# A change to a kernel

A Trainium2 kernel in Tile. Each change is traced through the code before it is run; then its result is given, and at the end why.

## The inputs

From the reference program:

~~~python
D_MODEL = 1024
BATCH = 1
SEQ = 1024
DEPTH = 1
PLE_DIM = 256
N_BRANCH = 4
BRANCH_W = D_MODEL // N_BRANCH
N_IN_BLOCKS = 10
CONV_A_WIDTH = 3
ATT_HEADS = 4
ATT_HEAD_DIM = BRANCH_W // ATT_HEADS
DSW_GROUPS = ((128, 1), (512, 4), (2048, 16))
SGU_CHUNK = 128
SGU_GROUPS = 4
CONF_KERNEL = 31
FFN_HIDDEN = -(-8 * D_MODEL // (3 * 256)) * 256
EPS = 1e-6
kernel_name = 'hybrid_parallel_gated_mixers'
_first_inputs = setup_inputs
_narrow_inputs = setup_inputs
~~~

The reference program's inputs, by name, type and shape:

~~~text
x: float32 [1, 1024, 1024]
p: float32 [1, 1, 1024, 256]
g_mix: float32 [1, 1024]
w_in: float32 [1, 1024, 2560]
conv_a: float32 [1, 3, 256]
sgu_ln_g: float32 [1, 256]
sgu_ln_b: float32 [1, 256]
sgu_w: float32 [1, 4, 128, 128]
sgu_b: float32 [1, 4, 128]
conf_dw: float32 [1, 31, 256]
conf_ln_g: float32 [1, 256]
conf_ln_b: float32 [1, 256]
w_branch: float32 [1, 4, 256, 1024]
w_merge_gate: float32 [1, 4, 1024, 1024]
w_out: float32 [1, 1024, 1024]
g_ffn: float32 [1, 1024]
w_ffn_in: float32 [1, 1024, 5632]
w_ffn_out: float32 [1, 2816, 1024]
g_ple: float32 [1, 1024]
w_ple_gate: float32 [1, 1024, 1024]
w_ple_proj: float32 [1, 256, 1024]
g_final: float32 [1024]
~~~

## The kernel

This version passes the check below.

~~~python
import math
from contextlib import ExitStack
import concourse.bass as bass
import concourse.tile as tile
from concourse import mybir
from concourse._compat import with_exitstack
F32 = mybir.dt.float32
F32R = mybir.dt.float32r
AF = mybir.ActivationFunctionType
ALU = mybir.AluOpType
P = 128
S = 1024
D = 1024
KD = D // P
NB = S // P
HID = 2816
NJ = HID // P
CA = 3
CK = 31
EPS = 1e-6
NEG = 3.0e38
CHUNKS = (2, 4, 4, 4, 4, 4)
V_GMIX, V_GFFN, V_GPLE, V_GFIN = 0, 8, 16, 24
V_CA = 32
V_CK = V_CA + 2 * CA
V_LNG = V_CK + 2 * CK
V_LNB = V_LNG + 2
V_END = V_LNB + 2
@with_exitstack
def mixers_kernel(ctx, tc, xT, pT, vec, mask, sgu_ln, sgu_wT, sgu_b, w_in, w_gate, w_br, w_out,
                  w_fi, w_fo, w_pg, w_pp, outT):
    nc = tc.nc
    const = ctx.enter_context(tc.tile_pool(name="const", bufs=1))
    xp = ctx.enter_context(tc.tile_pool(name="xp", bufs=16))
    wp = ctx.enter_context(tc.tile_pool(name="wp", bufs=2))
    gp = ctx.enter_context(tc.tile_pool(name="gp", bufs=1))
    sm = ctx.enter_context(tc.tile_pool(name="sm", bufs=4))
    psg = ctx.enter_context(tc.tile_pool(name="psg", bufs=3, space=bass.MemoryType.PSUM))
    psa = ctx.enter_context(tc.tile_pool(name="psa", bufs=2, space=bass.MemoryType.PSUM))
    SLOTS = {"T": 5, "sg": 2, "M": 8, "Y0": 4, "Y1": 8, "Y2": 4, "rs": 1}
    def T(name, dt=F32, w=S, tag="T"):
        return gp.tile([P, w], dt, tag=tag, name=name, padded_shape=[P, S], bufs=SLOTS[tag])
    def G(name):
        return psg.tile([P, S], F32, tag="g", name=name)
    def A(name):
        return psa.tile([P, 512], F32, tag="a", name=name)
    vs = const.tile([P, V_END], F32, name="vs")
    nc.sync.dma_start(vs, vec)
    epst = const.tile([P, 1], F32, name="epst")
    nc.vector.memset(epst, EPS)
    onesf = const.tile([P, P], F32, name="onesf")
    nc.vector.memset(onesf, 1.0)
    onesr = const.tile([P, P], F32R, name="onesr")
    nc.vector.tensor_copy(onesr, onesf)
    ident = const.tile([P, P], F32, name="ident")
    nc.gpsimd.affine_select(ident, onesf, pattern=[[-1, P]], compare_op=ALU.is_equal, fill=0.0,
                            base=0, channel_multiplier=1)
    def load_w(name, ap, n=S):
        out = []
        piece = min(n, 512)
        for c in range(0, n, piece):
            raw = wp.tile([P, piece], F32, tag=f"wr{piece}", name=f"{name}r{c}", bufs=2 if piece == 256 else 3)
            nc.sync.dma_start(raw, ap[:, c:c + piece] if len(ap.shape) == 2 else ap)
            hi = wp.tile([P, piece], F32R, tag=f"wh{piece}", name=f"{name}h{c}", bufs=2 if piece == 256 else 3)
            lo = wp.tile([P, piece], F32R, tag=f"wl{piece}", name=f"{name}l{c}", bufs=2 if piece == 256 else 3)
            nc.scalar.copy(hi, raw)
            nc.vector.tensor_sub(lo, raw, hi.bitcast(F32))
            out += [(hi[:, j:j + P], lo[:, j:j + P]) for j in range(0, piece, P)]
        return out
    def mm_k(ps, w, act, first, last, cols=(0, 512)):
        wh, wl = w
        ah, al = act
        n = 512
        for c in cols:
            nc.tensor.matmul(ps[:, c:c + n], wh, ah[:, c:c + n], start=first, stop=False)
        for c in cols:
            nc.tensor.matmul(ps[:, c:c + n], wh, al[:, c:c + n], start=False, stop=False)
        for c in cols:
            nc.tensor.matmul(ps[:, c:c + n], wl, ah[:, c:c + n], start=False, stop=last)
    def gemm(ps, w, acts):
        n = len(acts)
        for k in range(n):
            mm_k(ps, w[k], acts[k], k == 0, k == n - 1)
    class Norm:
        def __init__(self, name, gcol, alloc):
            self.name, self.gcol, self.parts, self.acc, self.alloc = name, gcol, [], None, alloc
        def add(self, k, x):
            g = vs[:, self.gcol + k:self.gcol + k + 1]
            hi, lo = self.alloc(f"{self.name}h{k}", k), self.alloc(f"{self.name}l{k}", k)
            nc.scalar.activation(hi, x, AF.Copy, scale=g)
            nc.vector.scalar_tensor_tensor(lo, x, g, hi.bitcast(F32), ALU.mult, ALU.subtract)
            self.parts.append((hi, lo))
            if self.acc is None:
                self.acc = T(f"{self.name}acc")
                nc.scalar.activation(self.acc, x, AF.Square)
            else:
                sq = T(f"{self.name}sq{k}")
                nc.scalar.activation(sq, x, AF.Square)
                nc.vector.tensor_add(self.acc, self.acc, sq)
        def rstd(self):
            return rsqrt_sum(self.name, self.acc, 1.0 / D, tag="rs")
    def rsqrt_sum(name, acc, scale, w=S, tag="T"):
        hi = T(name + "sh", F32R, w)
        lo = T(name + "sl", F32R, w)
        nc.scalar.copy(hi, acc)
        nc.vector.tensor_sub(lo, acc, hi.bitcast(F32))
        r = T(name + "r", F32, w, tag)
        for c in range(0, w, 512):
            n = min(512, w - c)
            ps = A(name + f"ps{c}")
            nc.tensor.matmul(ps[:, :n], onesr, hi[:, c:c + n], start=True, stop=False)
            nc.tensor.matmul(ps[:, :n], onesr, lo[:, c:c + n], start=False, stop=True)
            nc.scalar.activation(r[:, c:c + n], ps[:, :n], AF.Sqrt, bias=epst, scale=scale)
        nc.vector.reciprocal(r, r)
        return r
    def X(name, k=0):
        return xp.tile([P, S], F32R, tag="x", name=name)
    def Y(name, k):
        return T(name, F32R, S, "Y0" if k < 2 else "Y1" if k < 6 else "Y2")
    n1 = Norm("n1", V_GMIX, X)
    for k in range(KD):
        xt = T(f"x{k}", tag="M")
        nc.sync.dma_start(xt, xT[k * P:(k + 1) * P, :])
        n1.add(k, xt)
    acts = n1.parts
    maskt = T("maskt", tag="M")
    nc.sync.dma_start(maskt, mask)
    def proj_tile(i):
        w = load_w(f"wi{i}", w_in[i])
        ps = G(f"pj{i}")
        gemm(ps, w, acts)
        return ps
    rs = n1.rstd()
    qT, kT, vT = [], [], []
    for ct in range(2):
        for i, lst, nm in ((6 + ct, qT, "q"), (8 + ct, kT, "k")):
            ps = proj_tile(i)
            t = T(f"{nm}{ct}", tag="M")
            if nm == "q":
                nc.vector.scalar_tensor_tensor(t, ps, -(64.0 ** -0.5), rs, ALU.mult, ALU.mult)
            else:
                nc.vector.tensor_mul(t, ps, rs)
            lst.append(t)
    vtok = [T(f"vt{i}", tag="M") for i in range(2)]
    for ct in range(2):
        ps = proj_tile(10 + ct)
        t = T(f"v{ct}")
        nc.vector.tensor_mul(t, ps, rs)
        for half in range(2):
            pa = A(f"vtp{ct}{half}")
            for j in range(4):
                b = half * 4 + j
                nc.tensor.transpose(pa[:, j * P:(j + 1) * P], t[:, b * P:(b + 1) * P], ident)
            nc.scalar.copy(vtok[half].rearrange("p (b c) -> p b c", c=256)[:, :, ct * P:(ct + 1) * P],
                           pa.rearrange("p (b c) -> p b c", c=P))
    yb = [[T(f"yb{ct}{hl}", F32R, S, "Y0") for hl in "hl"] for ct in range(2)]
    prs = [T(f"pr{i}", tag="Y2") for i in range(2)]
    pts = [T(f"pt{i}", tag="Y2") for i in range(2)]
    for b in range(NB):
        L = (b + 1) * P
        osb = sm.tile([P, 256], F32, tag="osb", name=f"osb{b}", bufs=2)
        for h in range(4):
            ct, r0 = h // 2, (h % 2) * 64
            q = qT[ct][r0:r0 + 64, b * P:(b + 1) * P]
            sc = G(f"sc{b}{h}")
            for c in range(0, L, 512):
                n = min(512, L - c)
                nc.tensor.matmul(sc[:, c:c + n], q, kT[ct][r0:r0 + 64, c:c + n], start=True, stop=True)
            pr, pt = prs[h % 2], pts[h % 2]
            nm = sm.tile([P, 1], F32, tag="nm", name=f"nm{b}{h}")
            ls = sm.tile([P, 1], F32, tag="ls", name=f"ls{b}{h}")
            nc.vector.tensor_tensor_reduce(out=pr[:, :L], in0=sc[:, :L], in1=maskt[:, S - L:], scale=1.0,
                                           scalar=NEG, op0=ALU.add, op1=ALU.min, accum_out=nm)
            nc.scalar.activation(pr[:, :L], pr[:, :L], AF.Exp, bias=nm, scale=-1.0, accum_out=ls)
            rl = sm.tile([P, 1], F32, tag="rl", name=f"rl{b}{h}")
            nc.vector.reciprocal(rl, ls)
            for c in range(0, L, 512):
                n = min(512, L - c)
                pa = A(f"ptp{b}{h}{c}")
                for j in range(n // P):
                    nc.tensor.transpose(pa[:, j * P:(j + 1) * P], pr[:, c + j * P:c + (j + 1) * P], ident)
                nc.scalar.copy(pt[:, c:c + n], pa[:, :n])
            po = A(f"po{b}{h}")
            for j in range(b + 1):
                nc.tensor.matmul(po[:, :64], pt[:, j * P:(j + 1) * P],
                                 vtok[j // 4][:, (j % 4) * 256 + h * 64:(j % 4) * 256 + (h + 1) * 64],
                                 start=(j == 0), stop=(j == b))
            nc.vector.tensor_scalar(osb[:, h * 64:(h + 1) * 64], po[:, :64], rl, None, ALU.mult)
        pa = A(f"oT{b}")
        for ct in range(2):
            nc.tensor.transpose(pa[:, ct * P:(ct + 1) * P], osb[:, ct * P:(ct + 1) * P], ident)
        for ct in range(2):
            hi, lo = yb[ct]
            nc.scalar.copy(hi[:, b * P:(b + 1) * P], pa[:, ct * P:(ct + 1) * P])
            nc.vector.tensor_sub(lo[:, b * P:(b + 1) * P], pa[:, ct * P:(ct + 1) * P],
                                 hi[:, b * P:(b + 1) * P].bitcast(F32))
    def parts(name, t, tag):
        if tag == "X":
            hi, lo = X(name + "h"), X(name + "l")
        else:
            hi, lo = T(name + "h", F32R, S, tag), T(name + "l", F32R, S, tag)
        nc.scalar.copy(hi, t)
        nc.vector.tensor_sub(lo, t, hi.bitcast(F32))
        return hi, lo
    def causal_conv(acc, y, col, taps):
        for j in reversed(range(taps)):
            wj = vs[:, col + j:col + j + 1]
            d = taps - 1 - j
            if d == 0:
                nc.vector.tensor_scalar(acc, y, wj, None, ALU.mult)
            else:
                nc.vector.scalar_tensor_tensor(acc[:, d:], y[:, :S - d], wj, acc[:, d:], ALU.mult, ALU.add)
    cv = []
    for ct in range(2):
        ps = proj_tile(18 + ct)
        sg = T(f"cg{ct}")
        nc.vector.tensor_mul(sg, ps, rs)
        nc.scalar.activation(sg, sg, AF.Sigmoid)
        ps = proj_tile(16 + ct)
        y = T(f"cy{ct}", tag="Y1")
        nc.vector.tensor_mul(y, ps, rs)
        nc.vector.tensor_mul(y, y, sg)
        acc = T(f"cacc{ct}", tag="Y1")
        causal_conv(acc, y, V_CK + ct * CK, CK)
        cv.append(acc)
    ya = []
    for ct in range(2):
        ps = proj_tile(2 + ct)
        ac = T(f"ac{ct}", tag="sg")
        nc.vector.tensor_mul(ac, ps, rs)
        ps = proj_tile(4 + ct)
        ax = T(f"ax{ct}", tag="sg")
        nc.vector.tensor_mul(ax, ps, rs)
        nc.vector.tensor_mul(ax, ax, ac)
        causal_conv(ac, ax, V_CA + ct * CA, CA)
        ps = proj_tile(ct)
        nc.vector.tensor_mul(ax, ps, rs)
        nc.vector.tensor_mul(ax, ax, ac)
        ya.append(parts(f"ya{ct}", ax, "Y1"))
    lnb = sm.tile([P, 2, 256], F32, tag="lnb", name="lnb", bufs=1)
    nc.sync.dma_start(lnb, sgu_ln.partition_broadcast(P))
    sgc = T("sgc", F32, 6 * P, "M").rearrange("p (g c) -> p g c", c=P)
    bsg, wst = sgc[:, 0:2, :], sgc[:, 2:6, :]
    for g in range(4):
        nc.sync.dma_start(bsg[(g % 2) * 64:(g % 2) * 64 + 64, g // 2, :], sgu_b[g].partition_broadcast(64))
    nc.sync.dma_start(wst, sgu_wT)
    nc.gpsimd.affine_select(wst, wst, pattern=[[0, 4], [1, P]], compare_op=ALU.is_ge, fill=0.0, base=0,
                            channel_multiplier=-1)
    svt = [T(f"svt{i}", tag="Y1") for i in range(2)]
    for ct in range(2):
        ps = proj_tile(14 + ct)
        t = T(f"sv{ct}")
        nc.vector.tensor_mul(t, ps, rs)
        for half in range(2):
            pa = A(f"svp{ct}{half}")
            for j in range(4):
                b = half * 4 + j
                nc.tensor.transpose(pa[:, j * P:(j + 1) * P], t[:, b * P:(b + 1) * P], ident)
            nc.scalar.copy(svt[half].rearrange("p (b c) -> p b c", c=256)[:, :, ct * P:(ct + 1) * P],
                           pa.rearrange("p (b c) -> p b c", c=P))
    st = sm.tile([P, NB, 6], F32, tag="st", name="st", bufs=1)
    mv = sm.tile([P, NB, 2], F32, tag="mv", name="mv", bufs=1)
    for b in range(NB):
        v = svt[b // 4][:, (b % 4) * 256:(b % 4 + 1) * 256]
        nc.vector.bn_stats(st[:, b, :], v)
        nc.vector.bn_aggr(mv[:, b, :], st[:, b, :])
    sr = sm.tile([P, NB], F32, tag="sr", name="sr", bufs=1)
    nc.scalar.activation(sr, mv[:, :, 1], AF.Sqrt, bias=epst, scale=1.0)
    nc.vector.reciprocal(sr, sr)
    for b in range(NB):
        v = svt[b // 4][:, (b % 4) * 256:(b % 4 + 1) * 256]
        nc.vector.tensor_scalar(v, v, mv[:, b, 0:1], sr[:, b:b + 1], ALU.subtract, ALU.mult)
    for t in svt:
        tv = t.rearrange("p (b c) -> p b c", c=256)
        nc.vector.tensor_mul(tv, tv, lnb[:, 0:1, :].to_broadcast([P, 4, 256]))
        nc.vector.tensor_add(tv, tv, lnb[:, 1:2, :].to_broadcast([P, 4, 256]))
    yc = []
    for ct in range(2):
        ps = proj_tile(12 + ct)
        u = T(f"su{ct}")
        nc.vector.tensor_mul(u, ps, rs)
        mx = G(f"mx{ct}")
        for b in range(NB):
            for g2 in range(2):
                g = 2 * ct + g2
                nc.tensor.matmul(mx[g2 * 64:g2 * 64 + 64, b * P:(b + 1) * P],
                                 svt[b // 4][:, (b % 4) * 256 + g * 64:(b % 4) * 256 + (g + 1) * 64],
                                 wst[:, g, :], start=True, stop=True)
        t = T(f"sy{ct}")
        nc.vector.tensor_add(t.rearrange("p (b c) -> p b c", c=P), mx.rearrange("p (b c) -> p b c", c=P),
                             bsg[:, ct:ct + 1, :].to_broadcast([P, NB, P]))
        nc.vector.tensor_mul(t, t, u)
        yc.append(parts(f"yc{ct}", t, "Y1"))
    mu = G("cmu")
    for c in (0, 512):
        for ct in range(2):
            nc.tensor.matmul(mu[:, c:c + 512], onesf, cv[ct][:, c:c + 512], start=(ct == 0), stop=(ct == 1))
    for ct in range(2):
        nc.vector.scalar_tensor_tensor(cv[ct], mu, -1.0 / 256, cv[ct], ALU.mult, ALU.add)
    sq0, sq1 = T("csq0"), T("csq1")
    nc.scalar.activation(sq0, cv[0], AF.Square)
    nc.scalar.activation(sq1, cv[1], AF.Square)
    nc.vector.tensor_add(sq0, sq0, sq1)
    cr = rsqrt_sum("cln", sq0, 1.0 / 256)
    yd = []
    for ct in range(2):
        nc.vector.tensor_mul(cv[ct], cv[ct], cr)
        t = T(f"cs{ct}")
        nc.scalar.activation(t, cv[ct], AF.Silu, bias=vs[:, V_LNB + ct:V_LNB + ct + 1],
                             scale=vs[:, V_LNG + ct:V_LNG + ct + 1])
        yd.append(parts(f"yd{ct}", t, "Y2"))
    ys = (ya, yb, yc, yd)
    mgs = []
    for m in range(KD):
        mg = T(f"mg{m}", tag="M")
        for n, br in enumerate((0, 2, 1, 3)):
            w = load_w(f"wg{m}{br}", w_gate[br, m])
            ps = G(f"gt{m}{br}")
            gemm(ps, w, acts)
            sg = T(f"sg{m}{br}", tag="sg")
            nc.vector.tensor_mul(sg, ps, rs)
            nc.scalar.activation(sg, sg, AF.Sigmoid)
            pb = G(f"br{m}{br}")
            gemm(pb, load_w(f"wb{m}{br}", w_br[m, :, br * 256:(br + 1) * 256], 256), ys[br])
            if n == 0:
                nc.vector.tensor_mul(mg, sg, pb)
            else:
                nc.vector.tensor_mul(sg, sg, pb)
                nc.vector.tensor_add(mg, mg, sg)
        mgs.append(mg)
    mgs = [parts(f"m{m}", mg, "X") for m, mg in enumerate(mgs)]
    n2 = Norm("n2", V_GFFN, Y)
    x1 = []
    def finish_x(ps, m, norm, res, new=False):
        t = T(f"{norm.name}x{m}", tag="M") if new else res
        nc.vector.tensor_add(t, ps, res)
        norm.add(m, t)
        return t
    for m in range(KD):
        xr = T(f"xr{m}", tag="sg")
        nc.sync.dma_start(xr, xT[m * P:(m + 1) * P, :])
        ps = G(f"wo{m}")
        gemm(ps, load_w(f"wo{m}", w_out[m]), mgs)
        x1.append(finish_x(ps, m, n2, xr, True))
    r2 = n2.rstd()
    n3 = Norm("n3", V_GPLE, Y)
    x2 = []
    j = 0
    for ci, cn in enumerate(CHUNKS):
        fs = []
        k0 = j
        for _ in range(cn):
            pg = G(f"fg{j}")
            gemm(pg, load_w(f"wfg{j}", w_fi[j]), n2.parts)
            t = T(f"ft{j}", tag="sg")
            nc.vector.tensor_mul(t, pg, r2)
            nc.scalar.activation(t, t, AF.Silu)
            pu = G(f"fu{j}")
            gemm(pu, load_w(f"wfu{j}", w_fi[NJ + j]), n2.parts)
            nc.vector.tensor_mul(t, t, pu)
            nc.vector.tensor_mul(t, t, r2)
            fs.append(parts(f"f{j}", t, "X"))
            j += 1
        last = ci == len(CHUNKS) - 1
        per = 4 // cn
        for m0 in range(0, KD, per):
            w = load_w(f"wfo{ci}_{m0}", w_fo[:, m0:m0 + per, k0:k0 + cn, :], 512)
            for mm in range(per):
                m = m0 + mm
                ps = G(f"fo{ci}_{m}")
                gemm(ps, w[mm * cn:(mm + 1) * cn], fs)
                if last:
                    x2.append(finish_x(ps, m, n3, x1[m]))
                else:
                    nc.vector.tensor_add(x1[m], x1[m], ps)
    r3 = n3.rstd()
    def xparts(name, ap):
        t = T(name + "r", tag="sg")
        nc.sync.dma_start(t, ap)
        return parts(name, t, "X")
    pp = [xparts(f"pp{k}", pT[k * P:(k + 1) * P, :]) for k in range(2)]
    wpp = []
    for i in range(2):
        hi, lo = xparts(f"wpp{i}", w_pp[:, i * S:(i + 1) * S])
        wpp += [(hi[:, c:c + P], lo[:, c:c + P]) for c in range(0, S, P)]
    H = S // 2
    for hf in range(2):
        c0 = hf * H
        acc = T(f"oacc{hf}", F32, H)
        for m in range(KD):
            w = load_w(f"wpg{hf}{m}", w_pg[m])
            pg = A(f"pg{hf}{m}")
            po = A(f"pq{hf}{m}")
            for ps, ww, aa in ((pg, w, n3.parts), (po, wpp[2 * m:2 * m + 2], pp)):
                n = len(aa)
                for k in range(n):
                    mm_k(ps, ww[k], [t[:, c0:c0 + H] for t in aa[k]], k == 0, k == n - 1, cols=(0,))
            t = T(f"pt{hf}{m}", F32, H)
            nc.vector.tensor_mul(t, pg, r3[:, c0:c0 + H])
            nc.scalar.activation(t, t, AF.Sigmoid)
            nc.vector.tensor_mul(t, t, po)
            xs = x2[m][:, c0:c0 + H]
            nc.vector.tensor_add(xs, xs, t)
            if m == 0:
                nc.scalar.activation(acc, xs, AF.Square)
            else:
                nc.scalar.activation(t, xs, AF.Square)
                nc.vector.tensor_add(acc, acc, t)
        rf = rsqrt_sum(f"fin{hf}", acc, 1.0 / D, H)
        for m in range(KD):
            xs = x2[m][:, c0:c0 + H]
            nc.vector.scalar_tensor_tensor(xs, xs, vs[:, V_GFIN + m:V_GFIN + m + 1], rf, ALU.mult, ALU.mult)
            (nc.sync if m % 2 else nc.scalar).dma_start(outT[m * P:(m + 1) * P, c0:c0 + H], xs)
def _mask():
    import numpy as np
    i = np.arange(P)[:, None]
    col = np.arange(S)[None, :]
    d = i + P * (NB - 1 - col // P) - col % P
    n = ((d >= 0) & (d <= 128)).astype(np.int64)
    n += (d >= 0) & (d <= 512) & (d % 4 == 0)
    n += (d >= 0) & (d <= 2048) & (d % 16 == 0)
    out = np.full((P, S), NEG, np.float32)
    for c in (1, 2, 3):
        out[n == c] = -math.log(c)
    return out
def _layout(i):
    import numpy as np
    def tiles(w):
        k, m = w.shape
        return np.ascontiguousarray(w.reshape(k // P, P, m // P, P).transpose(2, 1, 0, 3)).reshape(m // P, P, k)
    def cols(v):
        return v.reshape(-1, P).T
    def taps(w):
        return np.concatenate([w[:, c * P:(c + 1) * P].T for c in range(2)], 1)
    a = {k: np.asarray(v) for k, v in i.items()}
    out = {}
    out["xT"] = a["x"][0].T
    out["pT"] = a["p"][0, 0].T
    out["vec"] = np.concatenate([cols(a["g_mix"][0]), cols(a["g_ffn"][0]), cols(a["g_ple"][0]), cols(a["g_final"]),
                                 taps(a["conv_a"][0]), taps(a["conf_dw"][0]),
                                 cols(a["conf_ln_g"][0]), cols(a["conf_ln_b"][0])], 1)
    out["mask"] = _mask()
    out["sgu_ln"] = np.stack([a["sgu_ln_g"][0], a["sgu_ln_b"][0]])
    out["sgu_wT"] = a["sgu_w"][0].transpose(2, 0, 1)
    out["sgu_b"] = a["sgu_b"][0]
    out["w_in"] = tiles(a["w_in"][0])
    out["w_gate"] = np.stack([tiles(w) for w in a["w_merge_gate"][0]])
    wb = a["w_branch"][0].reshape(4, 2, P, KD, P)
    out["w_br"] = wb.transpose(3, 2, 0, 1, 4).reshape(KD, P, S)
    out["w_out"] = tiles(a["w_out"][0])
    out["w_fi"] = tiles(a["w_ffn_in"][0])
    out["w_fo"] = a["w_ffn_out"][0].reshape(NJ, P, KD, P).transpose(1, 2, 0, 3)
    out["w_pg"] = tiles(a["w_ple_gate"][0])
    out["w_pp"] = a["w_ple_proj"][0].reshape(2, P, KD, P).transpose(1, 2, 0, 3).reshape(P, 2 * S)
    return {k: np.ascontiguousarray(v) for k, v in out.items()}
def kernel(**inputs):
    import numpy as np
    import concourse.bacc as bacc
    from concourse.bass_utils import run_bass_kernel_spmd as run
    nc = bacc.Bacc("TRN2", target_bir_lowering=False, num_devices=1, dynamic_dma_scratch_size=1024)
    arrays, args = {}, []
    for name, a in _layout(inputs).items():
        arrays[f"in_{name}"] = a
        args.append(nc.dram_tensor(f"in_{name}", a.shape, mybir.dt.from_np(a.dtype), kind="ExternalInput").ap())
    args.append(nc.dram_tensor("out_0", (D, S), F32, kind="ExternalOutput").ap())
    with tile.TileContext(nc) as tc:
        mixers_kernel(tc, *args)
    r = run(nc, [arrays], core_ids=[0])
    return np.ascontiguousarray(r.results[0]["out_0"].T)[None]
~~~

## The check

Each version is built for the chip and then run in the instruction-level simulator with its race detector on. The run must end, and the outputs must be finite and agree with the reference within bounds. A version can fail by a data race, a semaphore race, a deadlock, NaN or inf, wrong values, a read of memory that it has not written, or a refusal by the build. The simulator fills memory that was never written with NaN and refuses most reads of bytes that still belong to an earlier tile. Tile gives a tile its slot at its first write; tiles of one tag take their slots in the order in which the code first writes them, while other ready work may be reordered; a deadlock over slots is found when the kernel is built.

## Change 1, to the kernel above

~~~diff
--- before.py
+++ after.py
@@ -27,7 +27,7 @@
 V_LNB = V_LNG + 2
 V_END = V_LNB + 2
 @with_exitstack
-def mixers_kernel(ctx, tc, xT, pT, vec, mask, sgu_ln, sgu_wT, sgu_b, w_in, w_gate, w_br, w_out,
+def mixers_kernel(ctx, tc, xT, pT, vec, mask, sgu_ln, sgu_wT, sgu_b, w_in, w_tok, w_gate, w_br, w_out,
                   w_fi, w_fo, w_pg, w_pp, outT):
     nc = tc.nc
     const = ctx.enter_context(tc.tile_pool(name="const", bufs=1))
@@ -35,13 +35,19 @@
     wp = ctx.enter_context(tc.tile_pool(name="wp", bufs=2))
     gp = ctx.enter_context(tc.tile_pool(name="gp", bufs=1))
     sm = ctx.enter_context(tc.tile_pool(name="sm", bufs=4))
-    psg = ctx.enter_context(tc.tile_pool(name="psg", bufs=3, space=bass.MemoryType.PSUM))
+    psg = ctx.enter_context(tc.tile_pool(name="psg", bufs=2, space=bass.MemoryType.PSUM))
     psa = ctx.enter_context(tc.tile_pool(name="psa", bufs=2, space=bass.MemoryType.PSUM))
-    SLOTS = {"T": 5, "sg": 2, "M": 8, "Y0": 4, "Y1": 8, "Y2": 4, "rs": 1}
+    SLOTS = {"T": 4, "sg": 2, "at": 5, "vt": 2, "mk": 1, "sc": 1, "Y0": 4, "YA": 4, "YC": 4, "Y2": 4, "rs": 1}
+    BIG = ("at",) * 5 + ("vt",) * 2 + ("sc",)
     def T(name, dt=F32, w=S, tag="T"):
         return gp.tile([P, w], dt, tag=tag, name=name, padded_shape=[P, S], bufs=SLOTS[tag])
+    def M(name, k):
+        return T(name, tag=BIG[k])
+    turn = {"n": 0, "cycle": ("g", "g", "s")}
     def G(name):
-        return psg.tile([P, S], F32, tag="g", name=name)
+        tag = turn["cycle"][turn["n"] % len(turn["cycle"])]
+        turn["n"] += 1
+        return psg.tile([P, S], F32, tag=tag, name=name, bufs=2 if tag == "g" else 1)
     def A(name):
         return psa.tile([P, 512], F32, tag="a", name=name)
     vs = const.tile([P, V_END], F32, name="vs")
@@ -83,117 +89,189 @@
             mm_k(ps, w[k], acts[k], k == 0, k == n - 1)
     class Norm:
         def __init__(self, name, gcol, alloc):
-            self.name, self.gcol, self.parts, self.acc, self.alloc = name, gcol, [], None, alloc
+            self.name, self.gcol, self.parts, self.sums, self.alloc = name, gcol, [], [], alloc
         def add(self, k, x):
             g = vs[:, self.gcol + k:self.gcol + k + 1]
             hi, lo = self.alloc(f"{self.name}h{k}", k), self.alloc(f"{self.name}l{k}", k)
             nc.scalar.activation(hi, x, AF.Copy, scale=g)
             nc.vector.scalar_tensor_tensor(lo, x, g, hi.bitcast(F32), ALU.mult, ALU.subtract)
             self.parts.append((hi, lo))
-            if self.acc is None:
-                self.acc = T(f"{self.name}acc")
-                nc.scalar.activation(self.acc, x, AF.Square)
+            sq = T(f"{self.name}sq{k}")
+            nc.scalar.activation(sq, x, AF.Square)
+            if k == 0:
+                self.sums = [sq]
+            elif k < KD - 1:
+                nc.vector.tensor_add(self.sums[0], self.sums[0], sq)
             else:
-                sq = T(f"{self.name}sq{k}")
-                nc.scalar.activation(sq, x, AF.Square)
-                nc.vector.tensor_add(self.acc, self.acc, sq)
+                self.sums.append(sq)
         def rstd(self):
-            return rsqrt_sum(self.name, self.acc, 1.0 / D, tag="rs")
-    def rsqrt_sum(name, acc, scale, w=S, tag="T"):
-        hi = T(name + "sh", F32R, w)
-        lo = T(name + "sl", F32R, w)
-        nc.scalar.copy(hi, acc)
-        nc.vector.tensor_sub(lo, acc, hi.bitcast(F32))
+            return rsqrt_sum(self.name, self.sums, 1.0 / D, tag="rs")[0]
+    def rsqrt_sum(name, sums, scale, w=S, tag="T"):
+        nb = w // P
+        ps = A(name + "ss")
+        for b in range(nb):
+            for i, t in enumerate(sums):
+                nc.tensor.matmul(ps[:, b:b + 1], t[:, b * P:(b + 1) * P], onesf[:, 0:1], start=(i == 0),
+                                 stop=(i == len(sums) - 1))
+        sr = sm.tile([P, nb], F32, tag="sr", name=name + "sr", bufs=2, padded_shape=[P, NB])
+        nc.scalar.activation(sr, ps[:, :nb], AF.Sqrt, bias=epst, scale=scale)
+        nc.vector.reciprocal(sr, sr)
+        dg = T(name + "dg", F32, w)
+        nc.vector.tensor_mul(dg.rearrange("p (b c) -> p b c", c=P), ident.unsqueeze(1).to_broadcast([P, nb, P]),
+                             sr.unsqueeze(2).to_broadcast([P, nb, P]))
         r = T(name + "r", F32, w, tag)
         for c in range(0, w, 512):
             n = min(512, w - c)
             ps = A(name + f"ps{c}")
-            nc.tensor.matmul(ps[:, :n], onesr, hi[:, c:c + n], start=True, stop=False)
-            nc.tensor.matmul(ps[:, :n], onesr, lo[:, c:c + n], start=False, stop=True)
-            nc.scalar.activation(r[:, c:c + n], ps[:, :n], AF.Sqrt, bias=epst, scale=scale)
-        nc.vector.reciprocal(r, r)
-        return r
+            for j in range(0, n, P):
+                nc.tensor.matmul(ps[:, j:j + P], onesf, dg[:, c + j:c + j + P], start=True, stop=True)
+            nc.scalar.copy(r[:, c:c + n], ps[:, :n])
+        return r, sr
     def X(name, k=0):
         return xp.tile([P, S], F32R, tag="x", name=name)
     def Y(name, k):
-        return T(name, F32R, S, "Y0" if k < 2 else "Y1" if k < 6 else "Y2")
+        return T(name, F32R, S, ("Y0", "YA", "YC", "Y2")[k // 2])
+    first = (18, 16, 6)
+    ps1 = {i: G(f"pj{i}") for i in first}
+    w1 = {}
+    for n, i in enumerate(first):
+        w1[i] = [T(f"w1{hl}{i}", F32R, S, "Y0" if n < 2 else "YA") for hl in "hl"]
     n1 = Norm("n1", V_GMIX, X)
     for k in range(KD):
-        xt = T(f"x{k}", tag="M")
+        xt = M(f"x{k}", k)
         nc.sync.dma_start(xt, xT[k * P:(k + 1) * P, :])
+        if k % 4 == 0:
+            for i in first:
+                raw = wp.tile([P, 512], F32, tag="wr512", name=f"w1r{i}{k}", bufs=3)
+                nc.sync.dma_start(raw, w_in[i, :, k * P:k * P + 512])
+                hi, lo = (t[:, k * P:k * P + 512] for t in w1[i])
+                nc.scalar.copy(hi, raw)
+                nc.vector.tensor_sub(lo, raw, hi.bitcast(F32))
         n1.add(k, xt)
+        for i in first:
+            mm_k(ps1[i], [t[:, k * P:(k + 1) * P] for t in w1[i]], n1.parts[k], k == 0, k == KD - 1)
     acts = n1.parts
-    maskt = T("maskt", tag="M")
+    turn["cycle"] = ("g",)
+    maskt = T("maskt", tag="mk")
     nc.sync.dma_start(maskt, mask)
     def proj_tile(i):
+        if i in ps1:
+            return ps1[i]
         w = load_w(f"wi{i}", w_in[i])
         ps = G(f"pj{i}")
         gemm(ps, w, acts)
         return ps
-    rs = n1.rstd()
-    qT, kT, vT = [], [], []
-    for ct in range(2):
-        for i, lst, nm in ((6 + ct, qT, "q"), (8 + ct, kT, "k")):
+    rs, rtok = rsqrt_sum("n1", n1.sums, 1.0 / D, tag="rs")
+    rt = sm.tile([P, NB], F32, tag="rt", name="rt", bufs=1)
+    nc.vector.tensor_copy(rt, rtok)
+    def proj_tok(name, w_t, outs):
+        for half in range(2):
+            ps = [G(f"{name}{half}{j}") for j in range(2)]
+            for c in range(4):
+                raw = wp.tile([P, 512], F32, tag="wr512", name=f"{name}r{half}{c}", bufs=3)
+                nc.sync.dma_start(raw, w_t[:, c * 512:(c + 1) * 512])
+                hi = wp.tile([P, 512], F32R, tag="wh512", name=f"{name}h{half}{c}", bufs=3)
+                lo = wp.tile([P, 512], F32R, tag="wl512", name=f"{name}l{half}{c}", bufs=3)
+                nc.scalar.copy(hi, raw)
+                nc.vector.tensor_sub(lo, raw, hi.bitcast(F32))
+                for kk in range(2):
+                    k = 2 * c + kk
+                    wh, wl = hi[:, kk * 256:(kk + 1) * 256], lo[:, kk * 256:(kk + 1) * 256]
+                    for j in range(4):
+                        o = ps[j // 2][:, (j % 2) * 512:(j % 2) * 512 + 256]
+                        b = half * 4 + j
+                        ah, al = (t[:, b * P:(b + 1) * P] for t in acts[k])
+                        nc.tensor.matmul(o, ah, wh, start=(k == 0), stop=False)
+                        nc.tensor.matmul(o, ah, wl, start=False, stop=False)
+                        nc.tensor.matmul(o, al, wh, start=False, stop=(k == KD - 1))
+            for j in range(4):
+                b = half * 4 + j
+                nc.vector.tensor_scalar(outs[b], ps[j // 2][:, (j % 2) * 512:(j % 2) * 512 + 256], rt[:, b:b + 1],
+                                        None, ALU.mult)
+    cv, cy = [], []
+    def conf_gate(ct):
+        ps = proj_tile(18 + ct)
+        sg = T(f"cg{ct}")
+        nc.vector.tensor_mul(sg, ps, rs)
+        nc.scalar.activation(sg, sg, AF.Sigmoid)
+        ps = proj_tile(16 + ct)
+        y = T(f"cy{ct}", tag="YC")
+        nc.vector.tensor_mul(y, ps, rs)
+        nc.vector.tensor_mul(y, y, sg)
+        cy.append(y)
+    vtok = [T(f"vt{i}", tag="vt") for i in range(2)]
+    def qk(ct):
+        qs, kd = [], []
+        kl = None
+        for nm, i in (("q", 6 + ct), ("k", 8 + ct)):
             ps = proj_tile(i)
-            t = T(f"{nm}{ct}", tag="M")
+            t = T(f"{nm}{ct}")
             if nm == "q":
                 nc.vector.scalar_tensor_tensor(t, ps, -(64.0 ** -0.5), rs, ALU.mult, ALU.mult)
+                for h in range(2):
+                    a, b = slice(h * 64, h * 64 + 64), slice(64 - h * 64, 128 - h * 64)
+                    d = T(f"qs{ct}{h}", F32R, S, "at")
+                    nc.scalar.copy(d[a, :], t[a, :])
+                    nc.vector.tensor_sub(d[b, :], t[a, :], d[a, :].bitcast(F32))
+                    qs.append(d)
             else:
                 nc.vector.tensor_mul(t, ps, rs)
-            lst.append(t)
-    vtok = [T(f"vt{i}", tag="M") for i in range(2)]
-    for ct in range(2):
-        ps = proj_tile(10 + ct)
-        t = T(f"v{ct}")
-        nc.vector.tensor_mul(t, ps, rs)
-        for half in range(2):
-            pa = A(f"vtp{ct}{half}")
-            for j in range(4):
-                b = half * 4 + j
-                nc.tensor.transpose(pa[:, j * P:(j + 1) * P], t[:, b * P:(b + 1) * P], ident)
-            nc.scalar.copy(vtok[half].rearrange("p (b c) -> p b c", c=256)[:, :, ct * P:(ct + 1) * P],
-                           pa.rearrange("p (b c) -> p b c", c=P))
+                kl = T(f"kl{ct}", F32R, S, "at")
+                for h in range(2):
+                    a, b = slice(h * 64, h * 64 + 64), slice(64 - h * 64, 128 - h * 64)
+                    d = T(f"kd{ct}{h}", F32R, S, "at")
+                    nc.scalar.copy(d[a, :], t[a, :])
+                    nc.scalar.copy(d[b, :], t[a, :])
+                    nc.vector.tensor_sub(kl[a, :], t[a, :], d[a, :].bitcast(F32))
+                    kd.append(d)
+        return qs, kd, kl
     yb = [[T(f"yb{ct}{hl}", F32R, S, "Y0") for hl in "hl"] for ct in range(2)]
     prs = [T(f"pr{i}", tag="Y2") for i in range(2)]
     pts = [T(f"pt{i}", tag="Y2") for i in range(2)]
-    for b in range(NB):
-        L = (b + 1) * P
-        osb = sm.tile([P, 256], F32, tag="osb", name=f"osb{b}", bufs=2)
-        for h in range(4):
-            ct, r0 = h // 2, (h % 2) * 64
-            q = qT[ct][r0:r0 + 64, b * P:(b + 1) * P]
-            sc = G(f"sc{b}{h}")
-            for c in range(0, L, 512):
-                n = min(512, L - c)
-                nc.tensor.matmul(sc[:, c:c + n], q, kT[ct][r0:r0 + 64, c:c + n], start=True, stop=True)
-            pr, pt = prs[h % 2], pts[h % 2]
-            nm = sm.tile([P, 1], F32, tag="nm", name=f"nm{b}{h}")
-            ls = sm.tile([P, 1], F32, tag="ls", name=f"ls{b}{h}")
-            nc.vector.tensor_tensor_reduce(out=pr[:, :L], in0=sc[:, :L], in1=maskt[:, S - L:], scale=1.0,
-                                           scalar=NEG, op0=ALU.add, op1=ALU.min, accum_out=nm)
-            nc.scalar.activation(pr[:, :L], pr[:, :L], AF.Exp, bias=nm, scale=-1.0, accum_out=ls)
-            rl = sm.tile([P, 1], F32, tag="rl", name=f"rl{b}{h}")
-            nc.vector.reciprocal(rl, ls)
-            for c in range(0, L, 512):
-                n = min(512, L - c)
-                pa = A(f"ptp{b}{h}{c}")
-                for j in range(n // P):
-                    nc.tensor.transpose(pa[:, j * P:(j + 1) * P], pr[:, c + j * P:c + (j + 1) * P], ident)
-                nc.scalar.copy(pt[:, c:c + n], pa[:, :n])
-            po = A(f"po{b}{h}")
-            for j in range(b + 1):
-                nc.tensor.matmul(po[:, :64], pt[:, j * P:(j + 1) * P],
-                                 vtok[j // 4][:, (j % 4) * 256 + h * 64:(j % 4) * 256 + (h + 1) * 64],
-                                 start=(j == 0), stop=(j == b))
-            nc.vector.tensor_scalar(osb[:, h * 64:(h + 1) * 64], po[:, :64], rl, None, ALU.mult)
-        pa = A(f"oT{b}")
-        for ct in range(2):
-            nc.tensor.transpose(pa[:, ct * P:(ct + 1) * P], osb[:, ct * P:(ct + 1) * P], ident)
-        for ct in range(2):
-            hi, lo = yb[ct]
-            nc.scalar.copy(hi[:, b * P:(b + 1) * P], pa[:, ct * P:(ct + 1) * P])
-            nc.vector.tensor_sub(lo[:, b * P:(b + 1) * P], pa[:, ct * P:(ct + 1) * P],
-                                 hi[:, b * P:(b + 1) * P].bitcast(F32))
+    def attend(ct, qs, kd, kl):
+        for b in range(NB):
+            L = (b + 1) * P
+            osb = sm.tile([P, P], F32, tag="osb", name=f"osb{ct}{b}", bufs=2)
+            for h in range(2):
+                a = slice(h * 64, h * 64 + 64)
+                sc = psg.tile([P, S], F32, tag="s", name=f"sc{ct}{b}{h}", bufs=1)
+                q = qs[h][:, b * P:(b + 1) * P]
+                for c in range(0, L, 512):
+                    n = min(512, L - c)
+                    nc.tensor.matmul(sc[:, c:c + n], q, kd[h][:, c:c + n], start=True, stop=False)
+                    nc.tensor.matmul(sc[:, c:c + n], q[a, :], kl[a, c:c + n], start=False, stop=True)
+                pr, pt = prs[h], pts[h]
+                nm = sm.tile([P, 1], F32, tag="nm", name=f"nm{ct}{b}{h}")
+                ls = sm.tile([P, 1], F32, tag="ls", name=f"ls{ct}{b}{h}")
+                nc.vector.tensor_tensor_reduce(out=pr[:, :L], in0=sc[:, :L], in1=maskt[:, S - L:], scale=1.0,
+                                               scalar=NEG, op0=ALU.add, op1=ALU.min, accum_out=nm)
+                nc.scalar.activation(pr[:, :L], pr[:, :L], AF.Exp, bias=nm, scale=-1.0, accum_out=ls)
+                rl = sm.tile([P, 1], F32, tag="rl", name=f"rl{ct}{b}{h}")
+                nc.vector.reciprocal(rl, ls)
+                for c in range(0, L, 512):
+                    n = min(512, L - c)
+                    pa = A(f"ptp{ct}{b}{h}{c}")
+                    for j in range(n // P):
+                        nc.tensor.transpose(pa[:, j * P:(j + 1) * P], pr[:, c + j * P:c + (j + 1) * P], ident)
+                    nc.scalar.copy(pt[:, c:c + n], pa[:, :n])
+                po = A(f"po{ct}{b}{h}")
+                hc = ct * P + h * 64
+                for j in range(b + 1):
+                    nc.tensor.matmul(po[:, :64], pt[:, j * P:(j + 1) * P],
+                                     vtok[j // 4][:, (j % 4) * 256 + hc:(j % 4) * 256 + hc + 64],
+                                     start=(j == 0), stop=(j == b))
+                nc.vector.tensor_scalar(osb[:, h * 64:(h + 1) * 64], po[:, :64], rl, None, ALU.mult)
+            pa = A(f"oT{ct}{b}")
+            nc.tensor.transpose(pa[:, :P], osb, ident)
+            hi, lo = (t[:, b * P:(b + 1) * P] for t in yb[ct])
+            nc.scalar.copy(hi, pa[:, :P])
+            nc.vector.tensor_sub(lo, pa[:, :P], hi.bitcast(F32))
+    conf_gate(0)
+    at0 = qk(0)
+    proj_tok("vp", w_tok[0], [vtok[b // 4][:, (b % 4) * 256:(b % 4 + 1) * 256] for b in range(NB)])
+    conf_gate(1)
+    attend(0, *at0)
+    attend(1, *qk(1))
     def parts(name, t, tag):
         if tag == "X":
             hi, lo = X(name + "h"), X(name + "l")
@@ -210,61 +288,38 @@
                 nc.vector.tensor_scalar(acc, y, wj, None, ALU.mult)
             else:
                 nc.vector.scalar_tensor_tensor(acc[:, d:], y[:, :S - d], wj, acc[:, d:], ALU.mult, ALU.add)
-    cv = []
-    for ct in range(2):
-        ps = proj_tile(18 + ct)
-        sg = T(f"cg{ct}")
-        nc.vector.tensor_mul(sg, ps, rs)
-        nc.scalar.activation(sg, sg, AF.Sigmoid)
-        ps = proj_tile(16 + ct)
-        y = T(f"cy{ct}", tag="Y1")
-        nc.vector.tensor_mul(y, ps, rs)
-        nc.vector.tensor_mul(y, y, sg)
-        acc = T(f"cacc{ct}", tag="Y1")
-        causal_conv(acc, y, V_CK + ct * CK, CK)
-        cv.append(acc)
     ya = []
     for ct in range(2):
         ps = proj_tile(2 + ct)
-        ac = T(f"ac{ct}", tag="sg")
+        ac = T(f"ac{ct}")
         nc.vector.tensor_mul(ac, ps, rs)
         ps = proj_tile(4 + ct)
-        ax = T(f"ax{ct}", tag="sg")
+        ax = T(f"ax{ct}")
         nc.vector.tensor_mul(ax, ps, rs)
         nc.vector.tensor_mul(ax, ax, ac)
         causal_conv(ac, ax, V_CA + ct * CA, CA)
         ps = proj_tile(ct)
         nc.vector.tensor_mul(ax, ps, rs)
         nc.vector.tensor_mul(ax, ax, ac)
-        ya.append(parts(f"ya{ct}", ax, "Y1"))
+        ya.append(parts(f"ya{ct}", ax, "YA"))
     lnb = sm.tile([P, 2, 256], F32, tag="lnb", name="lnb", bufs=1)
     nc.sync.dma_start(lnb, sgu_ln.partition_broadcast(P))
-    sgc = T("sgc", F32, 6 * P, "M").rearrange("p (g c) -> p g c", c=P)
+    sgc = T("sgc", F32, 6 * P, "sc").rearrange("p (g c) -> p g c", c=P)
     bsg, wst = sgc[:, 0:2, :], sgc[:, 2:6, :]
     for g in range(4):
         nc.sync.dma_start(bsg[(g % 2) * 64:(g % 2) * 64 + 64, g // 2, :], sgu_b[g].partition_broadcast(64))
     nc.sync.dma_start(wst, sgu_wT)
     nc.gpsimd.affine_select(wst, wst, pattern=[[0, 4], [1, P]], compare_op=ALU.is_ge, fill=0.0, base=0,
                             channel_multiplier=-1)
-    svt = [T(f"svt{i}", tag="Y1") for i in range(2)]
-    for ct in range(2):
-        ps = proj_tile(14 + ct)
-        t = T(f"sv{ct}")
-        nc.vector.tensor_mul(t, ps, rs)
-        for half in range(2):
-            pa = A(f"svp{ct}{half}")
-            for j in range(4):
-                b = half * 4 + j
-                nc.tensor.transpose(pa[:, j * P:(j + 1) * P], t[:, b * P:(b + 1) * P], ident)
-            nc.scalar.copy(svt[half].rearrange("p (b c) -> p b c", c=256)[:, :, ct * P:(ct + 1) * P],
-                           pa.rearrange("p (b c) -> p b c", c=P))
+    svt = [T(f"svt{i}", tag="sg") for i in range(2)]
+    proj_tok("sp", w_tok[1], [svt[b // 4][:, (b % 4) * 256:(b % 4 + 1) * 256] for b in range(NB)])
     st = sm.tile([P, NB, 6], F32, tag="st", name="st", bufs=1)
     mv = sm.tile([P, NB, 2], F32, tag="mv", name="mv", bufs=1)
     for b in range(NB):
         v = svt[b // 4][:, (b % 4) * 256:(b % 4 + 1) * 256]
         nc.vector.bn_stats(st[:, b, :], v)
         nc.vector.bn_aggr(mv[:, b, :], st[:, b, :])
-    sr = sm.tile([P, NB], F32, tag="sr", name="sr", bufs=1)
+    sr = sm.tile([P, NB], F32, tag="svr", name="svr", bufs=1)
     nc.scalar.activation(sr, mv[:, :, 1], AF.Sqrt, bias=epst, scale=1.0)
     nc.vector.reciprocal(sr, sr)
     for b in range(NB):
@@ -290,7 +345,11 @@
         nc.vector.tensor_add(t.rearrange("p (b c) -> p b c", c=P), mx.rearrange("p (b c) -> p b c", c=P),
                              bsg[:, ct:ct + 1, :].to_broadcast([P, NB, P]))
         nc.vector.tensor_mul(t, t, u)
-        yc.append(parts(f"yc{ct}", t, "Y1"))
+        yc.append(parts(f"yc{ct}", t, "YC"))
+    for ct in range(2):
+        acc = T(f"cacc{ct}", tag="YC")
+        causal_conv(acc, cy[ct], V_CK + ct * CK, CK)
+        cv.append(acc)
     mu = G("cmu")
     for c in (0, 512):
         for ct in range(2):
@@ -300,19 +359,18 @@
     sq0, sq1 = T("csq0"), T("csq1")
     nc.scalar.activation(sq0, cv[0], AF.Square)
     nc.scalar.activation(sq1, cv[1], AF.Square)
-    nc.vector.tensor_add(sq0, sq0, sq1)
-    cr = rsqrt_sum("cln", sq0, 1.0 / 256)
+    cr = rsqrt_sum("cln", [sq0, sq1], 1.0 / 256)[0]
     yd = []
     for ct in range(2):
         nc.vector.tensor_mul(cv[ct], cv[ct], cr)
-        t = T(f"cs{ct}")
-        nc.scalar.activation(t, cv[ct], AF.Silu, bias=vs[:, V_LNB + ct:V_LNB + ct + 1],
+        nc.scalar.activation(cv[ct], cv[ct], AF.Silu, bias=vs[:, V_LNB + ct:V_LNB + ct + 1],
                              scale=vs[:, V_LNG + ct:V_LNG + ct + 1])
-        yd.append(parts(f"yd{ct}", t, "Y2"))
+        yd.append(parts(f"yd{ct}", cv[ct], "Y2"))
     ys = (ya, yb, yc, yd)
+    turn["cycle"] = ("g", "g", "s")
     mgs = []
     for m in range(KD):
-        mg = T(f"mg{m}", tag="M")
+        mg = M(f"mg{m}", m)
         for n, br in enumerate((0, 2, 1, 3)):
             w = load_w(f"wg{m}{br}", w_gate[br, m])
             ps = G(f"gt{m}{br}")
@@ -332,7 +390,7 @@
     n2 = Norm("n2", V_GFFN, Y)
     x1 = []
     def finish_x(ps, m, norm, res, new=False):
-        t = T(f"{norm.name}x{m}", tag="M") if new else res
+        t = M(f"{norm.name}x{m}", m) if new else res
         nc.vector.tensor_add(t, ps, res)
         norm.add(m, t)
         return t
@@ -386,27 +444,27 @@
     H = S // 2
     for hf in range(2):
         c0 = hf * H
-        acc = T(f"oacc{hf}", F32, H)
+        sums = []
         for m in range(KD):
             w = load_w(f"wpg{hf}{m}", w_pg[m])
-            pg = A(f"pg{hf}{m}")
-            po = A(f"pq{hf}{m}")
-            for ps, ww, aa in ((pg, w, n3.parts), (po, wpp[2 * m:2 * m + 2], pp)):
+            pg = G(f"pg{hf}{m}")
+            for c, ww, aa in ((512, wpp[2 * m:2 * m + 2], pp), (0, w, n3.parts)):
                 n = len(aa)
                 for k in range(n):
-                    mm_k(ps, ww[k], [t[:, c0:c0 + H] for t in aa[k]], k == 0, k == n - 1, cols=(0,))
+                    mm_k(pg[:, c:c + H], ww[k], [t[:, c0:c0 + H] for t in aa[k]], k == 0, k == n - 1, cols=(0,))
             t = T(f"pt{hf}{m}", F32, H)
-            nc.vector.tensor_mul(t, pg, r3[:, c0:c0 + H])
+            nc.vector.tensor_mul(t, pg[:, :H], r3[:, c0:c0 + H])
             nc.scalar.activation(t, t, AF.Sigmoid)
-            nc.vector.tensor_mul(t, t, po)
+            nc.vector.tensor_mul(t, t, pg[:, 512:512 + H])
             xs = x2[m][:, c0:c0 + H]
             nc.vector.tensor_add(xs, xs, t)
-            if m == 0:
-                nc.scalar.activation(acc, xs, AF.Square)
+            sq = T(f"osq{hf}{m}", F32, H, "sg") if m in (0, KD - 1) else t
+            nc.scalar.activation(sq, xs, AF.Square)
+            if m in (0, KD - 1):
+                sums.append(sq)
             else:
-                nc.scalar.activation(t, xs, AF.Square)
-                nc.vector.tensor_add(acc, acc, t)
-        rf = rsqrt_sum(f"fin{hf}", acc, 1.0 / D, H)
+                nc.vector.tensor_add(sums[0], sums[0], sq)
+        rf = rsqrt_sum(f"fin{hf}", sums, 1.0 / D, H)[0]
         for m in range(KD):
             xs = x2[m][:, c0:c0 + H]
             nc.vector.scalar_tensor_tensor(xs, xs, vs[:, V_GFIN + m:V_GFIN + m + 1], rf, ALU.mult, ALU.mult)
@@ -444,6 +502,9 @@
     out["sgu_wT"] = a["sgu_w"][0].transpose(2, 0, 1)
     out["sgu_b"] = a["sgu_b"][0]
     out["w_in"] = tiles(a["w_in"][0])
+    out["w_tok"] = np.stack([np.ascontiguousarray(
+        a["w_in"][0][:, c:c + 256].reshape(KD, P, 256).transpose(1, 0, 2)).reshape(P, KD * 256)
+        for c in (10 * P, 14 * P)])
     out["w_gate"] = np.stack([tiles(w) for w in a["w_merge_gate"][0]])
     wb = a["w_branch"][0].reshape(4, 2, P, KD, P)
     out["w_br"] = wb.transpose(3, 2, 0, 1, 4).reshape(KD, P, S)
~~~

### Trace

1. The diff, hunk by hunk.
 - Signature: new `w_tok` after `w_in`.
 - Pools: psg tags "g" (2 buffers) and "s" (1). `SLOTS` is recut: "M" becomes "at" 5, "vt" 2, "mk" 1, "sc" 1; "Y1" 8 becomes "YA" 4 and "YC" 4; "T" is 4.
 - `Norm` keeps `sums`. `rsqrt_sum` takes a list, makes per-token column sums, a diagonal tile "dg" and a broadcast matmul.
 - Opening: `w1` tiles in Y0/YA, and three open projections in PSUM.
 - `proj_tok` gives token-major v; `conf_gate` puts `cy` in "YC"; `qk` fills "at"; `attend` uses "s".
 - The convolution moves after the SGU block, with `cacc` in "YC". `ya` goes to "YA", `yc` to "YC", `svt` to "sg".
 - The merge uses `M(...)`; the tail uses `G` for pg, with `osq` in "sg".
 - `_layout` adds `w_tok` as [2, 128, 2048].

2. Space. PSUM: "g" is 2 x 4 KiB, "s" 1 x 4 KiB, "a" 2 x 2 KiB. That is 16 KiB, all 8 banks. SBUF big slots: before 5+2+8+4+8+4+1 = 32; after 4+2+5+2+1+1+4+4+4+4+1 = 32. The small tiles grow by tens of bytes, while osb halves. No space fault.

3. Arguments. `_layout` inserts `out["w_tok"]` after `w_in` and before `w_gate`, and the signature has the same order. `w_t[:, c*512:(c+1)*512]` covers k = 2c and 2c+1, 256 columns each, which matches the k-major layout. Columns 10*P and 14*P match the former projections 10/11 and 14/15.

4. Opening. `G` gives 18 to g, 16 to g, 6 to s; each of the two 512-column halves is its own bank, so the interleaved groups never share a zero region. Weights: at k = 0 columns 0..511 are written, at k = 4 columns 512..1023, before `mm_k` reads slice k. Y0 receives four w1 tiles and YA two. `yb` reuses Y0 once projections 18 and 16 finish. x0..x4 fit "at", x5 and x6 "vt", x7 "sc". In "T", sq0 lives on, sq1..sq6 pass through and sq7 is kept: 4 slots suffice.

5. `rsqrt_sum`. Column b of one bank gets start on its first matmul and then the second term before column b+1 starts. The Trainium skill's PSUM page says `first_mm` clears bits and not data, and that matmuls land in program order, so finished columns stay intact. `dg` is ident times sr per token; ones.T @ dg puts sr of token c in every row. The operands are F32 on both sides. Legal and correct.

6. Attention. `qs[h]` holds the high part on rows a and the low part on rows b; `kd[h]` holds the high k on both halves; the 128-row product plus `q[a] x kl[a]` gives hi*hi + lo*hi + hi*lo. `d[a]` is written before it is read by the subtraction, and both inputs start at the same partition. "at" holds qs 2, kl 1, kd 2 = 5; the second `qk(1)` waits for `attend(0)`. It closes. `proj_tok` puts each of its four outputs in its own bank (column 0 or 512 of two tiles), so that group structure closes too.

7. Tag "YC": 4 slots. The first writes in code order are:
 - `cy0` in `conf_gate(0)`, `cy1` in `conf_gate(1)`;
 - `yc0h`, `yc0l`, `yc1h`, `yc1l` from `yc.append(parts(f"yc{ct}", t, "YC"))`;
 - `cacc0`, `cacc1` from `acc = T(f"cacc{ct}", tag="YC")`;
 - later the n2 and n3 parts.

 Does anything free a slot before the fifth? cy0 takes slot 0, cy1 slot 1, yc0h slot 2, yc0l slot 3. `yc1h` needs one of them released.

8. Who releases? `cy0` is read last in `causal_conv(acc, cy[ct], ...)`, whose every instruction writes `acc`, that is `cacc0`. `cacc0` comes after yc1h and yc1l in the same tag, so it cannot obtain a slot first. cy1 likewise waits on cacc1. `yc0h/l` are read by `gemm(pb, load_w(...), ys[br])` with br = 2 for every m through m = 7. That branch's k = 1 term reads `yc1h`, which is unwritten. So yc1h waits on cy or yc0, and each of these waits on something behind yc1h.

9. Could reordering rescue it, as in the older code? There Y1's 8 slots held cy0, cacc0, cy1, cacc1 and four ya, then svt took the cy slots. yc0 could be served because `mx1` does not depend on yc0 and frees svt, and yc1 because the independent `cmu` chain frees cacc0 and cacc1, whose tiles had been written earlier. Here the convolution that would release a `cy` tile itself first-writes a later tile of the same tag. The ready work that could run ahead (`ya`, `svt`, `su1`, `sy1`) touches other tags and releases no YC slot. No schedule escapes.

10. Remaining places. "YA": ya0 and ya1, 4 tiles, after w1h6/w1l6 are freed. "Y2": prs and pts are freed after attention, then yd takes 4. "sc": x7, sgc, mg7, then n2x7 in turn. "sg" in the tail: osq at m = 0 and m = 7, two slots. pg and its product use columns 0 and 512, separate banks. None fails, and no operand checked above is refused while the instructions are recorded.

11. Weighing: the one fault is the circular wait over the four "YC" slots, certain on every schedule and met when slots are allocated at build, before any simulated run. The forecast is a deadlock found by the build.

Verdict before the run: it deadlocks (chance of passing: 4 in 100).

### Result

The version deadlocked.

~~~text
DeadlockException: Deadlock detected!
Tile wb10r0_3229 (needed by I-3230, InstDMACopy from kernel.py::69) is waiting for a slot of tag 'wr256' of pool 'wp' (bufs=2); all of that tag's slots are held by wb01r0_3058, wb03r0_3143.
Tile wb01h0_3060 (needed by I-3062, InstTensorCopy from kernel.py::72) is waiting for a slot of tag 'wh256' of pool 'wp' (bufs=2); all of that tag's slots are held by wb00h0_2891, wb02h0_2975.
Tile yc1h_2697 (needed by I-2699, InstTensorCopy from kernel.py::280) is waiting for a slot of tag 'YC' of pool 'gp' (bufs=4); all of that tag's slots are held by cy0_385, cy1_845, yc0h_2610, yc0l_2611.
Tile wg01h512_3001 (needed by I-3003, InstTensorCopy from kernel.py::72) is waiting for a slot of tag 'wh512' of pool 'wp' (bufs=3); all of that tag's slots are held by wg00h0_2826, wg00h512_2832, wg01h0_2995.
Tile wg10r0_3164 (needed by I-3165, InstDMACopy from kernel.py::69) is waiting for a slot of tag 'wr512' of pool 'wp' (bufs=3); all of that tag's slots are held by wg01r512_2999, wg03r0_3078, wg03r512_3084.
If the tiles on a line above must be live at the same time, raise bufs= for their tag or give some of them another tag.
  line 527, in kernel: with tile.TileContext(nc) as tc:
~~~

## Trying a fix

Steps 7 to 9 already found this fault. The message's line for tag 'YC' (bufs=4) shows it: yc1h_2697 waits while cy0_385, cy1_845, yc0h_2610 and yc0l_2611 hold every slot. The repair must give cacc0 and cacc1 their first writes before yc0h.

~~~diff
--- before.py
+++ after.py
@@ -330,4 +330,8 @@
         nc.vector.tensor_mul(tv, tv, lnb[:, 0:1, :].to_broadcast([P, 4, 256]))
         nc.vector.tensor_add(tv, tv, lnb[:, 1:2, :].to_broadcast([P, 4, 256]))
+    for ct in range(2):
+        acc = T(f"cacc{ct}", tag="YC")
+        causal_conv(acc, cy[ct], V_CK + ct * CK, CK)
+        cv.append(acc)
     yc = []
     for ct in range(2):
@@ -347,8 +351,4 @@
         nc.vector.tensor_mul(t, t, u)
         yc.append(parts(f"yc{ct}", t, "YC"))
-    for ct in range(2):
-        acc = T(f"cacc{ct}", tag="YC")
-        causal_conv(acc, cy[ct], V_CK + ct * CK, CK)
-        cv.append(acc)
     mu = G("cmu")
     for c in (0, 512):
~~~

The slots of "YC" now go to cy0, cy1, cacc0 and cacc1. The convolutions release the cy pair to yc0h and yc0l; the cmu chain, independent of yc, releases the cacc pair to yc1h and yc1l. While sy1 waits, three "T" slots remain, enough for csq0, csq1 and then clndg and clnr. No space is added. The remaining risk is that the release lies later in code order, or that a numerical fault was hidden. Chance of passing: 85 in 100.

The patched version passed the check.

The run confirms that the moved loop cures the circle and leaves the build, the race detector and the outputs clean; the patched version was not run on a chip. "The repair must give cacc0 and cacc1 their first writes before yc0h" is too strong: `cacc` tiles in another tag with free slots would also do. The patch gives up the convolution's place after the `yc` loop.

## Why change 1 failed

The deciding rule is given with the check: tiles of one tag are first written in code order, so when all slots of a tag are held and every release needs the waiting tile or one behind it in that tag, no slot is ever freed. Before change 1 each `acc` was allocated right after its `y`, under "Y1" with 8 slots, so the convolution that frees `y` never waited behind a `yc` tile.

On a chip. The build stops while the instructions are being ordered, so no program exists and nothing reaches a chip.

The trace in hindsight. The forecast of a deadlock was right, and steps 7 to 9 decided it. The build stopped there, so the failing version itself settles nothing about how the opening, `rsqrt_sum`, attention and tail of steps 4, 5, 6 and 10 run in the simulator. The patched version moves only the convolution loop and passed with those parts unchanged, which bears them out in the simulator. No second fault showed.

To carry over. When a change delays a computation so that its output tile is first written after other tiles of the same tag, list the tag's first writes in code order. At each first write that finds all slots held, check that some holder can be released without the waiting tile or a tile behind it in that tag. A release may need a later tile of the tag if that tile can still get a slot, as `cacc0` does in the patched version.
